# A change to a kernel

A Trainium2 kernel in raw Bass. Each change is traced through the code before it is run; then its result is given, and at the end why.

## The inputs

From the reference program:

~~~python
D_MODEL = 1024
BATCH = 1
SEQ = 256
DEPTH = 1
PLE_DIM = 256
D_FF = 2816
FFN_RES_WEIGHT = 0.5
NORM_EPS = 1e-6
Q_BLOCK = 128
MLA_HEADS = 8
MLA_NOPE = 64
MLA_ROPE = 32
MLA_QK = MLA_NOPE + MLA_ROPE
MLA_V = 64
Q_LORA = 384
KV_LORA = 256
ROPE_BASE = 10000.0
SB_HEADS = 8
SB_HEAD_DIM = 64
SB_WIDTH = SB_HEADS * SB_HEAD_DIM
MLA_WIDTH = MLA_HEADS * MLA_V
COL_CQ = Q_LORA
COL_CKV = KV_LORA
COL_KROPE = MLA_ROPE
COL_SB = 3 * SB_WIDTH
COL_GATES = 2 * D_MODEL
IN_COLS = COL_CQ + COL_CKV + COL_KROPE + COL_SB + COL_GATES
SPLITS = list(np.cumsum([COL_CQ, COL_CKV, COL_KROPE, COL_SB])[:])
DEPTH_2 = 2
N_A_LAYERS = DEPTH_2 // 2
N_B_LAYERS = DEPTH_2 - N_A_LAYERS
N_HEADS = 16
HEAD_DIM = 64
N_KV_GROUPS = 4
HEADS_PER_GROUP = N_HEADS // N_KV_GROUPS
D_FF_2 = 4 * D_MODEL
CONV_WIDTH = 3
CMP_BLOCK = 32
CMP_STRIDE = 16
SEL_BLOCK = 64
SEL_TOP_N = 16
WINDOW = 512
PHI_HIDDEN = 256
N_BUCKETS = 32
MAX_DISTANCE = 128
EPS = 1e-6
NEG_INF = -1e30
FORCED_SCORE = 1e9
def setup_inputs(seed=0):
    out = dict(first_inputs(seed))
    for name, value in second_inputs(seed + 1).items():
        if name != "x":
            out[name + "_2"] = value
    return out
def setup_inputs(seed=0):
    import zlib
    import numpy as np
    out = dict(_drawn_inputs(seed))
    spreads = {}
    factors = {'ffn1_norm': 5.319,
     'mix_norm': 4.787,
     'q_latent_norm': 8.0,
     'kv_latent_norm': 8.0,
     'q_head_norm': 8.0,
     'k_head_norm': 8.0,
     'ffn2_norm': 16.116,
     'ple_norm': 200.0,
     'kv_norm_2': 10.466,
     'cmp_pe_k_2': 200.0,
     'cmp_pe_v_2': 155.781,
     'rel_bias_2': 9.742,
     'norm_mix_2': 3.404,
     'norm_mlp_2': 8.0,
     'p': 5.334,
     'w_ple_gate': 7.445,
     'w_ple_proj': 5.198}
    for name, (base, spread) in spreads.items():
        noise = np.random.default_rng([zlib.crc32(name.encode()), seed]).standard_normal(out[name].shape)
        drawn = base * np.exp(spread * noise) if base else spread * noise
        out[name] = __import__('jax').numpy.asarray(drawn.astype(out[name].dtype))
    for name, factor in factors.items():
        out[name] = (out[name] * factor).astype(out[name].dtype)
    return out
~~~

## The kernel

This version passes the check below. Parts that the changes do not touch are left out, as marked.

~~~python
from contextlib import ExitStack
import numpy as np
import concourse.bass as bass
from concourse import mybir
F32 = mybir.dt.float32
F32R = mybir.dt.float32r
BF16 = mybir.dt.bfloat16
I32 = mybir.dt.int32
ALU = mybir.AluOpType
ACT = mybir.ActivationFunctionType
AX = mybir.AxisListType
P = 128
S = 256
D = 1024
KT = D // P
FF = 2816 // P
MF = 4096 // P // 2
EPS = 1e-6
NEG = -1e30
RING = 3
CH = 2048
HEADS, NOPE, ROPE = 8, 64, 32
QK = NOPE + ROPE
NCMP = S // 16 - 1
NVALID0 = 7
G_HEADS = 16
PAIRS = G_HEADS // 2
LINE = 384
SKEW = LINE + 1
UPDATES = 4
_sizes = [("ffn1", FF + FF // 2), ("latent", 3), ("sb_q", 2), ("sb_k", 2), ("sb_v", 2), ("q_up", 2),
          ("kv_up", 1), ("gates", 8), ("branch", 4), ("w_out", 4), ("ffn2", FF + FF // 2),
          ("ple_gate0", 1), ("ple_proj", 1), ("ple_gate", 3), ("conv_in", 12), ("conv_out", 4), ("mlp0", 2 * MF),
          ("kv_raw", 2), ("k_att", 2), ("nsa_q0", 1), ("nsa_gate", 1), ("nsa_q1", 1), ("phi_k", 2),
          ("nsa_q2", 1), ("phi_v", 2), ("nsa_q3", 1), ("v_att", 2), ("nsa_out", 4), ("mlp1", 2 * MF)]
C, _at = {}, 0
for _name, _n in _sizes:
    C[_name] = _at
    _at += _n
N_CHUNKS = _at
assert N_CHUNKS % RING == 0
NSA_Q = [C[f"nsa_q{j}"] for j in range(4)]
PHI = [C["phi_k"], C["phi_k"] + 1, C["phi_v"], C["phi_v"] + 1]
NSA_Q_BANK = (3, 6, 7, 5)
PHI_BANK = (1, 4)
PLE_GATE = [C["ple_gate0"]] + [C["ple_gate"] + j for j in range(3)]
_pieces = [("ffn1", 4), ("mix", 8), ("c_q", 2), ("c_kv", 1), ("o", 4), ("merged", 4), ("ffn2", 4), ("p", 1),
           ("ple", 8), ("mix0", 4), ("conv", 4), ("mlp0", 4), ("kv", 8), ("mix1", 4), ("blk_k", 1),
           ("blk_v", 1), ("o_nsa", 4), ("mlp1", 4)]
PC, NP, _at = {}, {}, 0
for _name, _n in _pieces:
# ... lines 52 to 60 left out
N_SMALL = _at
# ... lines 62 to 67 left out
N_CONST = _at
ACC, TURN, SUMS = 0, 4, 7
HID = {"ffn1": 0, "ffn2": FF, "mlp0": 2 * FF, "mlp1": 2 * FF + MF}
UPS = {"ffn1": FF, "ffn2": FF, "mlp0": MF, "mlp1": MF}
TILES = {"ffn1": FF, "ffn2": FF, "mlp0": 2 * MF, "mlp1": 2 * MF}
# ... lines 73 to 76 left out
ENDS = {"ffn1": 0, "ffn2": KT - 1}
SLOTS = (2, 0, 1)
DOWN_BANKS = (6, 0, 1, 2, 3, 0, 1, 2)
UPD = {"ffn1": 0, "mix": 8, "ffn2": 12, "ple": 20, "mix0": 24, "mlp0": 28, "kv": 36, "mlp1": 40, "final": 48}
NORMS = ["ffn1", "mix", "c_q", "c_kv", "head", "ffn2", "ple", "mix0", "mlp0", "kv", "mlp1", "final"]
NO = {n: i for i, n in enumerate(NORMS)}
# ... lines 83 to 87 left out
DRAIN = {"latent": 0, "sb": 3, "gates": 7, "conv": 15}
def down_of(stage, i):
    return C[stage] + UPS[stage] + i // 16, i // TILES[stage], i % TILES[stage] == TILES[stage] - 1
class Steps:
    def __init__(self, eng, sem):
        self.eng, self.sem, self.n = eng, sem, 0
    def inc(self, ins):
        ins.then_inc(self.sem, 1)
        self.n = self.n + 1
    def wait(self):
        self.eng.wait_ge(self.sem, self.n)
    def done(self, ins):
        self.inc(ins)
        self.wait()
def program(nc, x_t, p_t, positions, weights, small, consts, rel_bias, bias_rows, bias_skew, out):
    with ExitStack() as ctx:
        def sb(name, shape, dt=F32):
            return ctx.enter_context(nc.sbuf_tensor(name, shape, dt))
        def sem(name):
            return ctx.enter_context(nc.semaphore(name))
        bank = ctx.enter_context(nc.psum_tensor("bank", [P, 8, 512], F32))
# ... lines 109 to 120 left out
        x_f, y_f = sb("x_f", [P, KT, S]), sb("y_f", [P, KT, S])
        blk_k = nc.alloc_sbuf_tensor_at("blk_k", [P, 16, 2, 64], F32R, offset=f_at)
        y_hl = sb("y_hl", [P, KT, 2, S], F32R)
        hidden = nc.alloc_sbuf_tensor_at("hidden", [P, 2 * MF, 2, S], F32R, offset=over)
        second = sb("second", [P, 2, 2, S])
        x_h, x_l = x_hl[:, :, 0, :], x_hl[:, :, 1, :]
        y_h, y_l = y_hl[:, :, 0, :], y_hl[:, :, 1, :]
        blk_v = nc.alloc_sbuf_tensor_at("blk_v", [P, 16, 2, 64], F32R, offset=nc.sbuf_base)
        sq = sb("sq", [P, KT, S])
        hid_f = sb("hid_f", [P, 2, S])
# ... lines 131 to 158 left out
        ab_ready, sum_ready, r_ready, rt_mm, conv_full = (
            sem("ab_ready"), sem("sum_ready"), sem("r_ready"), sem("rt_mm"), sem("conv_full"))
        rope_ang, rope_sin = sem("rope_ang"), sem("rope_sin")
        sv_done, qk_raw, ss_head = sem("sv_done"), sem("qk_raw"), sem("ss_head")
        rq_mm, rq_done = sem("rq_mm"), sem("rq_done")
        r_head, bc_ready, normed, rot_ready, rope_cos, roped = (
            sem("r_head"), sem("bc_ready"), sem("normed"), sem("rot_ready"), sem("rope_cos"), sem("roped"))
        m_scores, m_max, m_exp, m_prob, m_pt, m_ptc, m_pv = (
            sem("m_scores"), sem("m_max"), sem("m_exp"), sem("m_prob"), sem("m_pt"), sem("m_ptc"), sem("m_pv"))
        s_z, s_abs, s_min, s_ln, s_l, s_e, s_x, s_a, s_pv = (
            sem("s_z"), sem("s_abs"), sem("s_min"), sem("s_ln"), sem("s_l"), sem("s_e"), sem("s_x"), sem("s_a"),
            sem("s_pv"))
        merged_done = sem("merged_done")
        ple_sig = sem("ple_sig")
        bias_ready, bias_out, bias_in = sem("bias_ready"), sem("bias_out"), sem("bias_in")
        bias_mm = sem("bias_mm")
        gates_done, ple_raw, g_raw = sem("gates_done"), sem("ple_raw"), sem("g_raw")
        kv_done, blk_ready = sem("kv_done"), sem("blk_ready")
        phi_t = sem("phi_t")
        phi_sig, phi_hid, phi_mm, cmp_done = sem("phi_sig"), sem("phi_hid"), sem("phi_mm"), sem("cmp_done")
        q_done, g_sig = sem("q_done"), sem("g_sig")
        n_rec, n_fac, n_own_done, n_far_done = sem("n_rec"), sem("n_fac"), sem("n_own_done"), sem("n_far_done")
        phi_low, phi_full, g_low = sem("phi_low"), sem("phi_full"), sem("g_low")
        n_near, n_ptx, g_tr, v_done = sem("n_near"), sem("n_ptx"), sem("g_tr"), sem("v_done")
        c_scores, c_sub, c_exp, c_prob, c_pt, c_ptc = (
            sem("c_scores"), sem("c_sub"), sem("c_exp"), sem("c_prob"), sem("c_pt"), sem("c_ptc"))
        n_scores, n_max, n_exp, n_pt, n_ptc, n_ptd, n_pv = (
            sem("n_scores"), sem("n_max"), sem("n_exp"), sem("n_pt"), sem("n_ptc"), sem("n_ptd"),
            sem("n_pv"))
        y_ready, stored = sem("y_ready"), sem("stored")
        def col(name, i=0, n=1):
            return par[:, SM[name] + i:SM[name] + i + n]
        def cst(name, n, i=0):
            return con[:, CN[name] + i:CN[name] + i + n]
        ident = cst("ident", P)
        flat = lambda t: t[:, :, :].rearrange("p a b -> p (a b)")
        x_flat, sq_flat, y_flat = flat(x_f), flat(sq), flat(y_f)
        x_hlf = x_hl[:, :, :, :].rearrange("p a b c -> p (a b c)")
        x_hf, x_lf = x_hlf[:, 0:KT * S], x_hlf[:, KT * S:2 * KT * S]
        by_l = lambda ap: ap.rearrange("p (l n) -> p l n", l=16)
        phi_second, phi_sum = second[0:60, 0, :, :], second[0:60, 1, :, :]
        two = lambda ap: ap.rearrange("p (a b) -> p a b", a=2)
        r_two = r_sb[:, :].rearrange("p (a b) -> p a b", a=1).to_broadcast([P, 2, S])
        m_p = [x_flat[:, 384 * i:384 * i + 384] for i in range(2)]
        m_t = [x_flat[:, 768 + 384 * i:1152 + 384 * i] for i in range(2)]
# ... lines 204 to 215 left out
        n_stat = [stat[:, 32 * i:32 * i + 32].rearrange("p (m q e b) -> p m q e b", m=4, q=2, e=2)
                  for i in range(3)]
        c_p = y_flat[:, 0:1024].rearrange("p (q t g n) -> p q t g n", q=2, t=4, g=4)
        c_t = y_flat[:, 1024:2048]
        c_n = (NVALID0, NCMP)
        cos_part = (v_pad[64:96, :, 0:S], t_ab[64:96, :, :])
# ... lines 222 to 227 left out
        def gate_parts(s):
            both = w_hi[:, s, 0:KT * P].rearrange("p (k b n) -> p k b n", k=KT, b=2)
            return both[:, :, 0, :], both[:, :, 1, :], raw[:, s, 0:KT * 64].rearrange("p (k n) -> p k n", k=KT)
        def n_parts(k):
            t, e = k // 2, k % 2
            far, own = n_far[t % 3][:, 512 * e:512 * e + 512], n_own[t % 3][:, 256 * e:256 * e + 256]
            return far[:, 0:256], far[:, 256:512], own[:, 0:128], own[:, 128:256]
        def n_scaled(eng, t, q):
            ap, n = (n_own[t % 3], 128) if q == 0 else (n_far[t % 3], 256)
            ap = ap.rearrange("p (e b n) -> p e b n", e=2, b=2)
            fac = n_stat[t % 3][:, 3, q, :, :].rearrange("p e (b n) -> p e b n", n=1).to_broadcast([P, 2, 2, n])
            return eng.tensor_tensor(ap, ap, fac, ALU.mult)
# ... lines 240 to 260 left out
        def _(pool):
# ... lines 262 to 267 left out
            def low(stage):
                b = HID[stage]
                for j in range(UPS[stage]):
                    pool.wait_ge(hid_hi, b + j + 1)
                    if stage in ("ffn1", "ffn2"):
                        at, src = slice(j, j + 1), hid_f[:, 0:1, :]
                    else:
                        at, src = slice(2 * j, 2 * j + 2), hid_f[:, :, :]
                    nc.gpsimd.tensor_tensor(hidden[:, at, 1, :], src, hidden[:, at, 0, :].bitcast(F32),
                                            ALU.subtract).then_inc(hid_lo, 1)
# ... lines 278 to 287 left out
            nc.gpsimd.memset(v_pad[:, :, 0:2], 0.0).then_inc(setup, 1)
            pool.wait_ge(bias_ready, 1)
            pool.dma_start(bias_rows.ap(), bias_1d[:, :]).then_inc(bias_out, 16)
            pool.wait_ge(bias_out, 16)
            pool.dma_start(bass.AP(tensor=bias_skew, offset=0, ap=[[P * SKEW, G_HEADS], [SKEW, P], [1, LINE]]),
                           bass.AP(tensor=bias_rows, offset=0, ap=[[LINE, G_HEADS], [0, P], [1, LINE]])
                           ).then_inc(bias_out, 16)
            pool.wait_ge(bias_out, 32)
            pool.wait_ge(m_pv, 2 * HEADS)
            pool.dma_start(heads[:, 0:2, :], p_t).then_inc(p_in, 16)
            pool.wait_ge(p_in, 16)
            low("ffn2")
            low("mlp0")
            pool.wait_ge(chunk_used, C["mlp0"] + 2 * MF)
            toeplitz = bass.AP(tensor=bias_skew, offset=P - 1, ap=[[LINE, P], [P * SKEW, G_HEADS], [1, S]])
            pool.dma_start(gate_or_bias[:, :, :], toeplitz).then_inc(bias_in, 16)
            pool.wait_ge(bias_in, 16)
            pool.wait_ge(op_lo, PC["mix1"] + 1)
            nc.gpsimd.memset(blk_k[:, :, :, 60:64].bitcast(F32), 0.0).then_inc(setup, 1)
            nc.gpsimd.memset(blk_v[:, :, :, 60:64].bitcast(F32), 0.0).then_inc(setup, 1)
            pool.wait_ge(op_lo, PC["blk_v"] + 1)
            nc.gpsimd.memset(y_flat[:, 0:1024], 0.0).then_inc(setup, 1)
            for t in range(PAIRS):
                pool.wait_ge(n_fac, t + 1)
                n_scaled(nc.gpsimd, t, 0).then_inc(n_own_done, 1)
                n_scaled(nc.gpsimd, t, 1).then_inc(n_far_done, 1)
            low("mlp1")
        @block.scalar
        def _(act):
            st = Steps(act, act_step)
            def split(c, s, turn):
                act.wait_ge(raw_landed[s], 16 * turn)
                dst, src = w_hi[:, s, :], raw[:, s, :]
                if c is not None and c == C["nsa_gate"]:
                    dst, src = gate_parts(s)[0], gate_parts(s)[2]
                nc.scalar.activation(dst, src, ACT.Copy).then_inc(hi_split, 1)
            def nxt(c):
                if c + RING < N_CHUNKS:
                    act.wait_ge(chunk_used, c + 1)
                    split(c + RING, c % RING, (c + RING) // RING + 1)
            def nxt_in(c0, j, i, step):
                c = c0 + j
                if isinstance(i, int):
                    nxt(c + i * step)
                    return
                act.wait_ge(chunk_used, i * step + (c + 1))
                split(None, c % RING, i * (step // RING) + (c // RING + 2))
            def hi(dst, src, full_sem=None, full_value=None, free=None):
                if full_sem is not None:
                    act.wait_ge(full_sem, full_value)
                if free is not None:
                    act.wait_ge(chunk_used, free)
                nc.scalar.activation(dst, src, ACT.Copy).then_inc(op_hi, 1)
            def gained_hi(dst, src, name, a, b):
                for t in range(a, b):
                    ins = nc.scalar.activation(dst[:, t - a, :], src[:, t - a, :], ACT.Copy, scale=col(name, t))
                ins.then_inc(op_hi, 1)
            def rsqrt(name, rows=slice(0, P), load=True):
                if load:
                    nc.scalar.preload_act_table_set("natural_log_exp_and_others")
                act.wait_ge(ms_ready, NO[name] + 1)
                st.done(nc.scalar.activation(t_a[rows, :], t_m[rows, :], ACT.Ln))
                nc.scalar.activation(t_exp[rows, :], t_a[rows, :], ACT.Exp, scale=-0.5).then_inc(r0_ready, 1)
# ... lines 351 to 364 left out
            def square(j):
                nc.scalar.activation(sq[:, 2 * j:2 * j + 2, :], h[:, 2 * j:2 * j + 2, :],
                                     ACT.Square).then_inc(sq_ready, 1)
            def norm(name, dst, free=None, chunks=(), last_chunk=None):
                operand(name, dst, free, chunks)
                if last_chunk is not None:
                    nxt(last_chunk)
                rsqrt(name)
            def second_half(stage, n, dst, src):
                nc.scalar.activation(dst, src, ACT.Copy).then_inc(second_out, 1)
# ... lines 375 to 451 left out
            def head_squares(p):
                dst = sq if p < 4 else x_f
                nc.scalar.activation(dst[0:QK, 2 * (p % 4):2 * (p % 4) + 2, :], heads[0:QK, 2 * p:2 * p + 2, :],
                                     ACT.Square).then_inc(sq_ready, 1)
# ... lines 456 to 465 left out
            def m_front(hd):
                act.wait_ge(m_max, hd + 1)
                for q in range(2):
                    c = slice(0, 128) if q == 0 else slice(128, 384)
                    o = 4 * (hd % 2) + q
                    nc.scalar.activation(m_p[hd % 2][:, c], m_p[hd % 2][:, c], ACT.Exp, scale=q_scale[:, q, hd:hd + 1],
                                         bias=stat[:, 8 + o:9 + o], accum_out=stat[:, 16 + o:17 + o]).then_inc(m_exp, 1)
            for hd in range(HEADS + 1):
# ... lines 474 to 489 left out
                if hd >= 2 and hd % 2 == 0:
                    t = hd // 2 - 1
                    act.wait_ge(m_pv, 2 * hd)
                    hi(y_h[:, t:8:4, :], two(bank[:, 4 + t % 2, :]), s_pv, hd)
            nxt(C["gates"] + 7)
            act.wait_ge(drained, DRAIN["gates"] + 8)
# ... lines 496 to 498 left out
            for half in range(2):
                nxt(C["branch"] + 2 * half)
                for j in range(2 * half, 2 * half + 2):
                    hi(x_h[:, 2 * j:2 * j + 2, :], x_f[:, 2 * j:2 * j + 2, :], merged_done, j + 1)
                nxt(C["branch"] + 2 * half + 1)
            w = C["w_out"]
            norm("ffn2", y_h, C["branch"] + 4, (w, w + 1, w + 2), w + 3)
            hi(x_h[:, 0:2, :], heads[:, 0:2, :], p_in, 16)
            ups("ffn2")
            downs("ffn2", "ple", y_h)
# ... lines 509 to 522 left out
            def conv_turn(i):
                nxt_in(c0, 0, i, 3)
                if not isinstance(i, int):
                    nxt_in(c0, 1, i, 3)
                act.wait_ge(conv_full, i + 1)
                nc.scalar.activation(y_h[:, bass.ds(i * 2, 2), :], y_f[:, bass.ds(i * 2, 2), :], ACT.Copy).then_inc(op_hi, 1)
                if isinstance(i, int):
                    nxt_in(c0, 1, i, 3)
                nxt_in(c0, 2, i, 3)
            with act.Fori(0, 3) as i:
                conv_turn(i)
            conv_turn(3)
            w = C["conv_out"]
            norm("mlp0", x_h, w, (w, w + 1, w + 2), w + 3)
            ups("mlp0")
            downs("mlp0", "kv", x_h)
            c = C["kv_raw"]
            nxt(c)
            for j in range(4):
                gained_hi(y_h[:, 2 * j:2 * j + 2, :], h[:, 2 * j:2 * j + 2, :], "mix1", 2 * j, 2 * j + 2)
            nxt(c + 1)
            for j in range(2):
                nxt(C["k_att"] + j)
            hi(blk_k[:, :, 0, 0:60], by_l(y_flat[:, 0:960]), blk_ready, 4)
            nxt(NSA_Q[0])
            act.wait_ge(chunk_used, C["nsa_gate"] + 1)
            nc.scalar.activation(second[0:48, 0, 0, :], bank[64:112, 2, 0:S], ACT.Copy).then_inc(g_low, 1)
            nxt(C["nsa_gate"])
            nxt(NSA_Q[1])
            act.wait_ge(g_tr, 1)
            nc.scalar.activation(nsa_g[:, :, :], bank[:, 5, 0:96].rearrange("p (a b) -> p a b", a=2),
                                 ACT.Sigmoid).then_inc(g_sig, 1)
            nxt(PHI[0])
            hi(blk_v[:, :, 0, 0:60], by_l(y_flat[:, 960:1920]), blk_ready, 8)
            def phi_gate(w):
                act.wait_ge(chunk_used, PHI[2 * w + 1] + 1)
                nc.scalar.activation(phi_second[:, w, :], bank[64:124, PHI_BANK[w], 0:256], ACT.Copy).then_inc(phi_low, 1)
                act.wait_ge(phi_full, w + 1)
                if w == 1:
                    act.wait_ge(phi_hid, 1)
                nc.scalar.activation(t_exp[0:60, :], phi_sum[:, w, :], ACT.Sigmoid).then_inc(phi_sig, 1)
            phi_gate(0)
            nxt(PHI[1])
            nxt(NSA_Q[2])
            nxt(PHI[2])
            phi_gate(1)
            nc.scalar.preload_act_table_set("natural_log_exp_and_others")
            nxt(PHI[3])
            def n_exps(k):
                act.wait_ge(n_max, k + 1)
                ns = n_stat[k // 2 % 3]
                for m, ap in enumerate(n_parts(k)):
                    q, e, b = 1 - m // 2, k % 2, m % 2
                    nc.scalar.activation(ap, ap, ACT.Exp, scale=-1.0, bias=ns[:, 1, q, e, b:b + 1],
                                         accum_out=ns[:, 2, q, e, b:b + 1]).then_inc(n_exp, 1)
            def n_copies(t):
                act.wait_ge(n_pt, 2 * t + 1)
                if t >= 2:
                    act.wait_ge(n_pv, t - 1)
                nc.scalar.activation(nsa_t[:, t % 2, 0, 0:512], bank[:, 5, :], ACT.Copy).then_inc(n_ptc, 1)
                if t % 2 == 0:
                    act.wait_ge(n_pt, 2 * t + 2)
                    nc.scalar.activation(nsa_t[:, t % 2, :, 512:768], two(bank[:, 7, :]), ACT.Copy).then_inc(n_ptx, 1)
            def v_in(w):
                act.wait_ge(chunk_used, C["v_att"] + w + 1)
                for t in range(2):
                    nc.scalar.activation((n_vs, n_vw)[w][:, t, :], bank[:, 6 + w, t * 256:t * 256 + 256], ACT.Copy,
                                         scale=r_tok[:, 0, t:t + 1]).then_inc(v_done, 1)
            nxt(NSA_Q[3])
            n_exps(0)
            n_exps(1)
# ... lines 594 to 602 left out
            nxt(C["v_att"] + 1)
            for t in range(2, PAIRS + 2):
                if t < PAIRS:
                    n_exps(2 * t)
                n_copies(t - 2)
                if t < PAIRS:
                    n_exps(2 * t + 1)
                if t == 2:
                    act.wait_ge(c_pt, 1)
                    nc.scalar.activation(c_t[:, 512:1024], bank[:, 1, :], ACT.Copy).then_inc(c_ptc, 1)
                if t in (5, 7, 9):
                    m = (t - 5) // 2
                    hi(y_h[:, 2 * m:2 * m + 2, :], two(bank[:, m % 2, :]), n_pv, 2 * m + 2)
            hi(y_h[:, 6:8, :], two(bank[:, 1, :]), n_pv, PAIRS)
            w = C["nsa_out"]
            norm("mlp1", x_h, w, (w, w + 1, w + 2), w + 3)
# ... lines 619 to 621 left out
        def _(dve):
            st = Steps(dve, dve_step)
            V = nc.vector
            def split(s, count):
                dve.wait_ge(hi_split, count)
                V.tensor_tensor(w_lo[:, s, :], raw[:, s, :], w_hi[:, s, :].bitcast(F32), ALU.subtract).then_inc(lo_split, 1)
            def nxt(c):
                if c + RING == C["nsa_gate"]:
                    g_hi, g_lo, g_raw_ = gate_parts(c % RING)
                    dve.wait_ge(hi_split, c + RING + 1)
                    V.tensor_tensor(g_lo, g_raw_, g_hi.bitcast(F32), ALU.subtract).then_inc(lo_split, 1)
                elif c + RING < N_CHUNKS:
                    split(c % RING, c + RING + 1)
            def nxt_in(c0, j, i, step):
                if isinstance(i, int):
                    nxt(c0 + j + i * step)
                    return
                split((c0 + j) % RING, i * step + (c0 + j + RING + 1))
            made = [0]
            def lo(dst, src, hi_part):
                made[0] += 1
                dve.wait_ge(op_hi, made[0])
                V.tensor_tensor(dst, src, hi_part.bitcast(F32), ALU.subtract).then_inc(op_lo, 1)
# ... lines 645 to 657 left out
            def gained_lo(dst, src, hi_part, name, a, b):
                made[0] += 1
                dve.wait_ge(op_hi, made[0])
                for t in range(a, b):
                    ins = V.scalar_tensor_tensor(out=dst[:, t - a, :], in0=src[:, t - a, :], scalar=col(name, t),
                                                 in1=hi_part[:, t - a, :].bitcast(F32), op0=ALU.mult,
                                                 op1=ALU.subtract)
                ins.then_inc(op_lo, 1)
            def operand_piece(name, d_h, d_l, j):
                assert made[0] == PC[name] + j
                a = slice(2 * j, 2 * j + 2)
                gained_lo(d_l[:, a, :], h[:, a, :], d_h[:, a, :], name, 2 * j, 2 * j + 2)
            def sum_step(name, j):
                dve.wait_ge(sq_ready, SQ[name] + j + 1)
                st.done(V.tensor_tensor(sq[:, 0:2, :], sq[:, 0:2, :], sq[:, 2 * j:2 * j + 2, :], ALU.add))
                if j == 3:
                    V.tensor_tensor(sq[:, 0, :], sq[:, 0, :], sq[:, 1, :], ALU.add).then_inc(sum_ready, 1)
            def sum_tiles(name):
                for j in range(1, 4):
                    sum_step(name, j)
            def update_piece(scale, j):
                hj = h[:, 2 * j:2 * j + 2, :]
                V.scalar_tensor_tensor(out=hj, in0=two(bank[:, ACC + j, :]), scalar=scale, in1=hj, op0=ALU.mult,
                                       op1=ALU.add).then_inc(h_upd, 1)
            def project_out(stage, following, d_h, d_l):
                c = C[stage]
                for j in range(4):
                    dve.wait_ge(chunk_used, c + j + 1)
                    update_piece(1.0, j)
                    if j >= 1:
                        operand_piece(following, d_h, d_l, j - 1)
                    if j < 3:
                        nxt(c + j)
                operand_piece(following, d_h, d_l, 3)
                sum_tiles(following)
                nxt(c + 3)
            def factor(name, bk=SUMS):
                rsqrt(name, bank[:, bk, 0:S], r_out=r_sb[:, :])
# ... lines 696 to 744 left out
            def angles():
                R = slice(64, 96)
# ... lines 747 to 844 left out
            def gates_in(j):
                dve.wait_ge(chunk_used, C["gates"] + j + 1)
                V.tensor_tensor(gate[:, 2 * j:2 * j + 2, :], two(bank[:, 6 + j % 2, :]), r_two,
                                ALU.mult).then_inc(drained, 1)
                nxt(C["gates"] + j)
            def rope(p):
                y = heads[64:96, 2 * p:2 * p + 2, :]
                dve.wait_ge(rot_ready, p + 1)
                if p >= 1:
                    dve.wait_ge(roped, p)
                b = two(bank[64:96, pair_bank[p], :])
                sin = rope_tab[64:96, 1:2, :].to_broadcast([32, 2, S])
                st.done(V.tensor_tensor(hid_f[64:96, :, :], b, sin, ALU.mult))
                dve.wait_ge(rope_cos, p + 1)
                V.tensor_tensor(y, hid_f[64:96, :, :], cos_part[p % 2], ALU.add).then_inc(roped, 1)
# ... lines 860 to 881 left out
            for hd in range(HEADS + 1):
# ... lines 883 to 928 left out
                if hd >= 2 and hd % 2 == 0:
                    t = hd // 2 - 1
                    lo(y_l[:, t:8:4, :], two(bank[:, 4 + t % 2, :]), y_h[:, t:8:4, :])
            gates_in(7)
            dve.wait_ge(gates_done, 4)
            mla = (hid_f, sq[:, 2:4, :])
            for half in range(2):
# ... lines 936 to 951 left out
                for j in range(2 * half, 2 * half + 2):
                    lo(x_l[:, 2 * j:2 * j + 2, :], x_f[:, 2 * j:2 * j + 2, :], x_h[:, 2 * j:2 * j + 2, :])
                nxt(c + 1)
            project_out("w_out", "ffn2", y_h, y_l)
            factor("ffn2")
            lo(x_l[:, 0:2, :], heads[:, 0:2, :], x_h[:, 0:2, :])
            ups("ffn2")
            downs("ffn2", 0.5, "ple", y_h, y_l)
# ... lines 960 to 1027 left out
            def raw_in(w):
                dve.wait_ge(chunk_used, C["kv_raw"] + w + 1)
                V.tensor_tensor(kv_f[w][:, :, :], two(bank[:, TURN + w, :]), r_two, ALU.mult).then_inc(kv_done, 1)
            def blocks(w, halves):
                dve.wait_ge(kv_done, w + 1)
                pe = col("pe_k" if w == 0 else "pe_v", 0, 16)
                for half in halves:
                    for e in range(2):
                        rows = slice(64 * half, 64 * half + 64)
                        src = kv_f[w][64 * e:64 * e + 64, :, :].rearrange("p a (n l) -> p l a n", l=16)
                        dst = y_flat[rows, 960 * w:960 * w + 960].rearrange("p (l g n) -> p l g n", l=16, g=4)
                        V.tensor_tensor(dst[:, :, e:4:2, :], src[:, :, :, half:half + NCMP],
                                        pe[rows, :].rearrange("p (l a n) -> p l a n", a=1, n=1).to_broadcast(
                                            [64, 16, 2, NCMP]), ALU.add).then_inc(blk_ready, 1)
            def keys_in(w):
                dve.wait_ge(chunk_used, C["k_att"] + w + 1)
                V.tensor_tensor((n_ks, n_kw)[w], two(bank[:, (6, 0)[w], :]), r_two, ALU.mult).then_inc(kv_done, 1)
            for w in range(2):
                raw_in(w)
                nxt(C["kv_raw"] + w)
                for j in range(2 * w, 2 * w + 2):
                    operand_piece("mix1", y_h, y_l, j)
            for w in range(2):
                keys_in(w)
                nxt(C["k_att"] + w)
                blocks(0, (w,))
            dve.wait_ge(rt_mm, 2)
            st.done(V.tensor_copy(r_tok[:, 0, :], bank[:, SUMS, 0:256:128]))
            lo(blk_k[:, :, 1, 0:60], by_l(y_flat[:, 0:960]), blk_k[:, :, 0, 0:60])
            def query(j):
                dve.wait_ge(chunk_used, NSA_Q[j] + 1)
                V.scalar_tensor_tensor(out=n_q[:, 2 * j:2 * j + 2, :], in0=two(bank[:, NSA_Q_BANK[j], :]),
                                       scalar=0.125, in1=r_two, op0=ALU.mult, op1=ALU.mult).then_inc(q_done, 1)
            query(0)
            nxt(NSA_Q[0])
            dve.wait_ge(g_low, 1)
            st.done(V.tensor_tensor(t_a[0:48, :], bank[0:48, 2, 0:S], second[0:48, 0, 0, :], ALU.add))
            V.tensor_tensor(t_a[0:48, :], t_a[0:48, :], r_sb[0:48, :], ALU.mult).then_inc(g_raw, 1)
            nxt(C["nsa_gate"])
            blocks(1, (0,))
            query(1)
            nxt(NSA_Q[1])
            blocks(1, (1,))
            nxt(PHI[0])
            lo(blk_v[:, :, 1, 0:60], by_l(y_flat[:, 960:1920]), blk_v[:, :, 0, 0:60])
            dve.wait_ge(g_sig, 1)
            g0 = nsa_g[:, 0, 0:48:3]
            st.done(V.tensor_scalar(g0, g0, cst("has_any", 1), None, ALU.mult))
            V.memset(mv[:, 1, 0:64], 0.0)
            def phi_silu(w):
                dve.wait_ge(phi_low, w + 1)
                V.tensor_tensor(phi_sum[:, w, :], bank[0:60, PHI_BANK[w], 0:256], phi_second[:, w, :],
                                ALU.add).then_inc(phi_full, 1)
                dve.wait_ge(phi_full, w + 1)
                dve.wait_ge(phi_sig, w + 1)
                V.tensor_tensor(phi_h[:, w, :], phi_sum[:, w, :], t_exp[0:60, :], ALU.mult).then_inc(phi_hid, 1)
            phi_silu(0)
            nxt(PHI[1])
            query(2)
            nxt(NSA_Q[2])
            nxt(PHI[2])
            phi_silu(1)
            nxt(PHI[3])
            dve.wait_ge(bias_in, 16)
            def n_tops(k):
                t, e, ns = k // 2, k % 2, n_stat[k // 2 % 3]
                bias = gate_or_bias[:, NSA_ORDER[k], :]
                dve.wait_ge(n_scores, k + 1)
                if t >= 3:
                    dve.wait_ge(n_pt, 2 * (t - 2))
                a, b = bank[:, 2 + e, :], bank[:, 4, 256 * e:256 * e + 256]
                for m, (dst, src) in enumerate(zip(n_parts(k), (a[:, 0:256], a[:, 256:512], b[:, 0:128],
                                                                b[:, 128:256]))):
                    if m == 2:
                        dve.wait_ge(n_scores, 2 * t + 2)
                    ins = V.tensor_tensor_reduce(dst, src, bias if m < 2 else bias[:, 128:256], -1.0, 3e38,
                                                 ALU.add, ALU.min, ns[:, 1, 1 - m // 2, e, m % 2:m % 2 + 1])
                ins.then_inc(n_max, 1)
            def n_factors(t):
                ns, at = n_stat[t % 3], 3 * NSA_ORDER[2 * t] + 1
                g = nsa_g[:, :, :].rearrange("p q (e x) -> p q e x", e=4)[:, :, 2 * (t // 4):2 * (t // 4) + 2,
                                                                        at % 12:at % 12 + 2]
                dve.wait_ge(n_exp, 8 * t + 8)
                V.reciprocal(ns[:, 3], ns[:, 2]).then_inc(n_rec, 1)
                dve.wait_ge(n_rec, t + 1)
                V.tensor_tensor(ns[:, 3], ns[:, 3], g, ALU.mult).then_inc(n_fac, 1)
            def n_copies(t):
                dve.wait_ge(n_pt, 2 * t + 2)
                if t >= 2:
                    dve.wait_ge(n_pv, t - 1)
                V.tensor_copy(nsa_t[:, t % 2, 1, 0:512], bank[:, 6, :]).then_inc(n_ptd, 1)
                if t % 2 == 1:
                    V.tensor_copy(nsa_t[:, t % 2, :, 512:768], two(bank[:, 7, :])).then_inc(n_ptx, 1)
# ... lines 1121 to 1134 left out
            ins.then_inc(cmp_done, 1)
            nxt(NSA_Q[3])
            n_factors(0)
            c_max, c_sum, c_rec, c_fac = (c_stat[:, m, :, :] for m in range(4))
# ... lines 1139 to 1147 left out
                st.done(V.tensor_reduce(by_head(c_max[:, q, :]), c, AX.X, ALU.max))
                mx = c_max[:, q, :].rearrange("p (t g n) -> p t g n", t=4, n=1).to_broadcast([P, 4, 4, c_n[q]])
                V.tensor_tensor(c, c, mx, ALU.subtract).then_inc(c_sub, 1)
            n_tops(2)
            n_tops(3)
            dve.wait_ge(c_exp, 2)
            for q in range(2):
                c = c_p[:, q, :, :, 0:c_n[q]]
                st.done(V.tensor_reduce(by_head(c_sum[:, q, :]), c, AX.X, ALU.add))
            st.done(V.reciprocal(c_rec, c_sum))
            for q in range(2):
                g0 = nsa_g[:, q, 0:48:3].rearrange("p (g t) -> p t g", g=4)
                st.done(V.tensor_tensor(by_head(c_fac[:, q, :]), by_head(c_rec[:, q, :]), g0, ALU.mult))
                c = c_p[:, q, :, :, 0:c_n[q]]
                fac = c_fac[:, q, :].rearrange("p (t g n) -> p t g n", t=4, n=1).to_broadcast([P, 4, 4, c_n[q]])
                V.tensor_tensor(c, c, fac, ALU.mult).then_inc(c_prob, 1)
            nxt(C["v_att"])
            for t in range(2, PAIRS + 2):
                if t < PAIRS:
                    n_tops(2 * t)
                if t - 1 < PAIRS:
                    n_factors(t - 1)
                if t < PAIRS:
                    n_tops(2 * t + 1)
                n_copies(t - 2)
                if t == 2:
                    dve.wait_ge(c_pt, 1)
                    V.tensor_copy(c_t[:, 0:512], bank[:, 0, :]).then_inc(c_ptc, 1)
                if t == PAIRS:
                    nxt(C["v_att"] + 1)
                if t in (5, 7, 9):
                    m = (t - 5) // 2
                    lo(y_l[:, 2 * m:2 * m + 2, :], two(bank[:, m % 2, :]), y_h[:, 2 * m:2 * m + 2, :])
            lo(y_l[:, 6:8, :], two(bank[:, 1, :]), y_h[:, 6:8, :])
            project_out("nsa_out", "mlp1", x_h, x_l)
            factor("mlp1")
            st.done(V.tensor_tensor(t_b[:, :], r_sb[:, :], r_sb[:, :], ALU.mult))
            ups("mlp1")
            downs("mlp1", 1.0, "final", None, None)
            factor("final")
            for t in range(KT):
                ins = V.scalar_tensor_tensor(out=x_f[:, t, :], in0=h[:, t, :], scalar=col("final", t),
                                             in1=r_sb[:, :], op0=ALU.mult, op1=ALU.mult)
                if t % 2 == 1:
                    ins.then_inc(y_ready, 1)
        @block.tensor
        def _(pe):
            mm = nc.tensor.matmul
            def product(out_, s, c, m, x, start, stop, **kw):
                mm(out_, w_hi[:, s, c:c + m], x[:, 0, :], start=start, stop=False, **kw)
                mm(out_, w_hi[:, s, c:c + m], x[:, 1, :], start=False, stop=False, **kw)
                return mm(out_, w_lo[:, s, c:c + m], x[:, 0, :], start=False, stop=stop, **kw)
            def wide(out_, s, c, m, x, start, stop):
                kw = dict(skip_group_check=True)
                mm(out_, w_hi[:, s, c:c + m], x, start=start, stop=False, **kw)
                return mm(out_[:, 0:S], w_lo[:, s, c:c + m], x[:, 0, :], start=False, stop=stop, **kw)
            def arrived(count):
                pe.wait_ge(lo_split, count)
# ... lines 1206 to 1253 left out
            def sum_squares(count, bk=SUMS, tile=0):
                pe.wait_ge(sum_ready, count)
                mm(bank[:, bk, 0:S], ones[:, :], sq[:, tile, :], start=True, stop=True).then_inc(ss_ready, 1)
            def transposed_factors(c, *srcs):
                pe.wait_ge(r_ready, c)
                for n, src in enumerate(srcs):
                    for t in range(2):
                        ins = nc.tensor.transpose(bank[:, SUMS, 256 * n + P * t:256 * n + P * t + P],
                                                  src[:, P * t:P * t + P], ident)
                ins.then_inc(rt_mm, 1)
# ... lines 1264 to 1289 left out
            def project(name, banks, x, piece, waits=None):
                for j, bk in enumerate(banks):
                    c = C[name] + j
                    arrived(c + 1)
                    if waits is not None and waits[j] is not None:
                        pe.wait_ge(drained, waits[j])
                    pair(c % RING, bk, x, piece if j == 0 else None).then_inc(chunk_used, 1)
# ... lines 1297 to 1337 left out
            def gate_unit(u, ks=range(KT)):
                j, t = u // 2, u % 2
                c = C["gates"] + j
                if t == 0:
                    arrived(c + 1)
                    if j >= 2:
                        pe.wait_ge(drained, DRAIN["gates"] + j - 1)
                for k in ks:
                    last = product(bank[:, 6 + j % 2, t * S:(t + 1) * S], c % RING, k * 256 + t * P, P, x_hl[:, k, :, :], k == 0, k == KT - 1)
                if t == 1 and k == KT - 1:
                    last.then_inc(chunk_used, 1)
# ... lines 1349 to 1357 left out
            def rotate(p):
                pe.wait_ge(normed, p + 1)
                mm(bank[64:96, pair_bank[p], :], con[64:96, CN["rot"]:CN["rot"] + 32],
                   heads[64:96, 2 * p:2 * p + 2, :].rearrange("p a b -> p (a b)"), start=True,
                   stop=True).then_inc(rot_ready, 1)
# ... lines 1363 to 1370 left out
            def key_factors(p):
                for e in range(2):
                    hd = 2 * p + e
                    row = con[0:16, CN["ident"] + hd:CN["ident"] + hd + 1].to_broadcast([16, QK])
                    ins = mm(bank[0:QK, pair_bank[p], e * S:e * S + S], row, t_b[0:16, :], start=True, stop=True)
                ins.then_inc(bc_ready, 1)
# ... lines 1377 to 1475 left out
            pair(c % RING, TURN + 1, x_hl).then_inc(chunk_used, 1)
            project("k_att", [6, 0], x_hl, None)
            transposed_factors(2, r_sb)
            T = nc.tensor.transpose
            kw = dict(skip_group_check=True)
            def query(j):
                c = NSA_Q[j]
                arrived(c + 1)
                pair(c % RING, NSA_Q_BANK[j], y_hl, "mix1" if j == 0 else None).then_inc(chunk_used, 1)
            def n_score(t):
                if t >= 1:
                    pe.wait_ge(n_max, 2 * t)
                j = t // 4
                def piece(e, o, tok, keys):
                    r = slice(64 * e, 64 * e + 64)
                    return mm(o, n_q[r, t, tok], heads[r, keys[0], keys[1]], start=True, stop=True, **kw)
                q0, q1 = slice(0, 128), slice(128, 256)
                sel, win = (8 + j, slice(0, 256)), (10 + j, slice(0, 256))
                near = (slice(8 + j, 12, 2), slice(0, 128))
                piece(0, bank[:, 4, 0:256], q0, near).then_inc(n_near, 1)
                piece(1, bank[:, 3, 0:256], q1, sel)
                piece(0, bank[:, 2, 0:256], q1, sel)
                piece(1, bank[:, 3, 256:512], q1, win)
                piece(0, bank[:, 2, 256:512], q1, win).then_inc(n_scores, 1)
                pe.wait_ge(n_near, t + 1)
                piece(1, bank[:, 4, 256:512], q0, near).then_inc(n_scores, 1)
            def n_turn(t):
                for e in range(2):
                    (s1, w1, s0, w0) = n_parts(2 * t + e)
                    pe.wait_ge(n_far_done, t + 1)
                    pe.wait_ge(n_own_done, t + 1)
                    if t >= 1:
                        pe.wait_ge((n_ptc, n_ptd)[e], t)
                        pe.wait_ge(n_ptx, t)
                    a, b = bank[:, 5 + e, :], bank[:, 7, 256 * e:256 * e + 256]
                    T(a[:, 0:128], s0, ident)
                    T(a[:, 128:256], s1[:, 0:128], ident)
                    T(a[:, 256:384], w0, ident)
                    T(a[:, 384:512], w1[:, 0:128], ident)
                    T(b[:, 0:128], s1[:, 128:256], ident)
                    T(b[:, 128:256], w1[:, 128:256], ident).then_inc(n_pt, 1)
            def n_out(t):
                pe.wait_ge(n_ptc, t + 1)
                pe.wait_ge(n_ptd, t + 1)
                pe.wait_ge(n_ptx, t + 1)
                if t >= 4 and t % 2 == 0:
                    pe.wait_ge(op_lo, PC["o_nsa"] + t // 2 - 1)
                for part in range(5):
                    for e in range(2):
                        grp = 2 * (t // 4) + e
                        cols, own = slice(64 * grp, 64 * grp + 64), slice(32 * grp, 32 * grp + NCMP)
                        nt = nsa_t[:, t % 2, e, :]
                        o = bank[64 * e:64 * e + 64, t // 2 % 2, (t % 2) * S:(t % 2) * S + S]
# ... lines 1529 to 1554 left out
            def compress(w):
                pe.wait_ge(op_lo, PC["blk_k"] + w + 1)
                for half in range(2):
                    c = PHI[2 * w + half]
                    arrived(c + 1)
                    for l in range(8):
                        o = bank[:, PHI_BANK[w], 0:256]
                        both = (blk_k, blk_v)[w][:, 8 * half + l, :, :].rearrange("p a b -> p (a b)")
                        wh, wl = (t[:, c % RING, l * 256:l * 256 + 256] for t in (w_hi, w_lo))
                        mm(o, both, wh, start=half == 0 and l == 0, stop=False)
                        last = mm(o, both, wl, start=False, stop=half == 1 and l == 7)
                    last.then_inc(chunk_used, 1)
# ... lines 1567 to 1593 left out
            def value(w):
                c = C["v_att"] + w
                arrived(c + 1)
                tokens(c % RING, lambda t: bank[:, 6 + w, t * 256:t * 256 + 256], 256, range(KT), x_hl, 0, True,
                       True).then_inc(chunk_used, 1)
# ... lines 1599 to 1609 left out
            value(1)
            for t in range(2, PAIRS + 3):
                if t < PAIRS:
                    n_score(t)
                if t == 2:
                    pe.wait_ge(v_done, 4)
                if t - 2 < PAIRS:
                    n_turn(t - 2)
                if t == 2:
                    for q in range(2):
                        pe.wait_ge(c_prob, q + 1)
                        for i in range(4):
                            at = (i % 2) * S + q * P
                            ins = T(bank[:, i // 2, at:at + P],
                                    y_flat[:, 512 * q + 128 * i:512 * q + 128 * i + 128], ident)
                    ins.then_inc(c_pt, 1)
                if t == 3:
# ... lines 1627 to 1633 left out
NSA_ORDER = [(2 * (t // 4) + e) * 4 + t % 4 for t in range(8) for e in range(2)]
def make_constants():
    c = np.zeros((P, N_CONST), np.float32)
    def put(name, a, row=0):
        c[row:row + a.shape[0], CN[name]:CN[name] + a.shape[1]] = a
# ... lines 1639 to 1665 left out
    def add(a):
        a = a.reshape(P, -1)
        n = -(-a.shape[1] // CH) * CH
        a = np.concatenate([a, np.zeros((P, n - a.shape[1]), np.float32)], 1)
        chunks.extend(a[:, k:k + CH] for k in range(0, n, CH))
    def rows(a, kt=None):
        return a.reshape(-1, P, a.shape[1]).transpose(1, 0, 2)
    def pairs(a):
        for n in range(0, a.shape[1], 256):
            add(rows(a[:, n:n + 256]))
    def down(w_out):
        n = w_out.shape[0] // P
        add(w_out.reshape(n, P, KT, P).transpose(1, 2, 0, 3))
    def ffn(w_in, w_out):
        n = FF * P
        for f in range(FF):
            add(rows(np.concatenate([w_in[:, f * P:f * P + P], w_in[:, n + f * P:n + f * P + P]], 1)))
        down(w_out)
    def mlp(w1, w2):
        for j in range(MF):
            add(rows(w1[:, 256 * j:256 * j + 256]))
        down(w2)
# ... lines 1688 to 1741 left out
    def put(name, a):
        s[:a.shape[0], SM[name]:SM[name] + a.shape[1]] = a
# ... lines 1744 to 1755 left out
def kernel(**inputs):
# ... lines 1757 to 1770 left out
    aps = {k: nc.dram_tensor(k, a.shape, mybir.dt.from_np(a.dtype), kind="ExternalInput").ap()
           for k, a in arrays.items()}
    bias_rows = nc.dram_tensor("bias_rows", (16, 384), F32)
    bias_skew = nc.dram_tensor("bias_skew", (G_HEADS, P * SKEW), F32)
    out = nc.dram_tensor("out_t", (P, KT, S), F32, kind="ExternalOutput").ap()
# ... lines 1776 to 1780 left out
~~~

## The check

Each version is built for the chip and then run in the instruction-level simulator with its race detector on. The run must end, and the outputs must be finite and agree with the reference within bounds. A version can fail by a data race, a semaphore race, a deadlock, NaN or inf, wrong values, a read of memory that it has not written, or a refusal by the build. The simulator fills memory that was never written with NaN and refuses most reads of bytes that still belong to an earlier tile.

## Change 1, to the kernel above

~~~diff
--- before.py
+++ after.py
@@ -307,7 +307,7 @@
             nc.gpsimd.memset(blk_v[:, :, :, 60:64].bitcast(F32), 0.0).then_inc(setup, 1)
             pool.wait_ge(op_lo, PC["blk_v"] + 1)
             nc.gpsimd.memset(y_flat[:, 0:1024], 0.0).then_inc(setup, 1)
-            for t in range(PAIRS):
+            for t in range(PAIRS - 1):
                 pool.wait_ge(n_fac, t + 1)
                 n_scaled(nc.gpsimd, t, 0).then_inc(n_own_done, 1)
                 n_scaled(nc.gpsimd, t, 1).then_inc(n_far_done, 1)
@@ -543,17 +543,17 @@
             nxt(c + 1)
             for j in range(2):
                 nxt(C["k_att"] + j)
-            hi(blk_k[:, :, 0, 0:60], by_l(y_flat[:, 0:960]), blk_ready, 4)
+            hi(blk_k[:, :, 0, 0:60], by_l(y_flat[:, 0:960]), blk_ready, 6)
             nxt(NSA_Q[0])
             act.wait_ge(chunk_used, C["nsa_gate"] + 1)
             nc.scalar.activation(second[0:48, 0, 0, :], bank[64:112, 2, 0:S], ACT.Copy).then_inc(g_low, 1)
+            hi(blk_v[:, :, 0, 0:60], by_l(y_flat[:, 960:1920]), blk_ready, 8)
             nxt(C["nsa_gate"])
             nxt(NSA_Q[1])
             act.wait_ge(g_tr, 1)
             nc.scalar.activation(nsa_g[:, :, :], bank[:, 5, 0:96].rearrange("p (a b) -> p a b", a=2),
                                  ACT.Sigmoid).then_inc(g_sig, 1)
             nxt(PHI[0])
-            hi(blk_v[:, :, 0, 0:60], by_l(y_flat[:, 960:1920]), blk_ready, 8)
             def phi_gate(w):
                 act.wait_ge(chunk_used, PHI[2 * w + 1] + 1)
                 nc.scalar.activation(phi_second[:, w, :], bank[64:124, PHI_BANK[w], 0:256], ACT.Copy).then_inc(phi_low, 1)
@@ -561,8 +561,8 @@
                 if w == 1:
                     act.wait_ge(phi_hid, 1)
                 nc.scalar.activation(t_exp[0:60, :], phi_sum[:, w, :], ACT.Sigmoid).then_inc(phi_sig, 1)
+            nxt(PHI[1])
             phi_gate(0)
-            nxt(PHI[1])
             nxt(NSA_Q[2])
             nxt(PHI[2])
             phi_gate(1)
@@ -1047,29 +1047,32 @@
                 nxt(C["kv_raw"] + w)
                 for j in range(2 * w, 2 * w + 2):
                     operand_piece("mix1", y_h, y_l, j)
-            for w in range(2):
-                keys_in(w)
-                nxt(C["k_att"] + w)
-                blocks(0, (w,))
+            keys_in(0)
+            nxt(C["k_att"])
+            blocks(0, (0,))
+            blocks(1, (0,))
+            keys_in(1)
+            nxt(C["k_att"] + 1)
+            blocks(0, (1,))
             dve.wait_ge(rt_mm, 2)
             st.done(V.tensor_copy(r_tok[:, 0, :], bank[:, SUMS, 0:256:128]))
+            blocks(1, (1,))
             lo(blk_k[:, :, 1, 0:60], by_l(y_flat[:, 0:960]), blk_k[:, :, 0, 0:60])
             def query(j):
                 dve.wait_ge(chunk_used, NSA_Q[j] + 1)
                 V.scalar_tensor_tensor(out=n_q[:, 2 * j:2 * j + 2, :], in0=two(bank[:, NSA_Q_BANK[j], :]),
                                        scalar=0.125, in1=r_two, op0=ALU.mult, op1=ALU.mult).then_inc(q_done, 1)
+            nxt(NSA_Q[0])
             query(0)
-            nxt(NSA_Q[0])
             dve.wait_ge(g_low, 1)
             st.done(V.tensor_tensor(t_a[0:48, :], bank[0:48, 2, 0:S], second[0:48, 0, 0, :], ALU.add))
             V.tensor_tensor(t_a[0:48, :], t_a[0:48, :], r_sb[0:48, :], ALU.mult).then_inc(g_raw, 1)
             nxt(C["nsa_gate"])
-            blocks(1, (0,))
             query(1)
+            lo(blk_v[:, :, 1, 0:60], by_l(y_flat[:, 960:1920]), blk_v[:, :, 0, 0:60])
             nxt(NSA_Q[1])
-            blocks(1, (1,))
             nxt(PHI[0])
-            lo(blk_v[:, :, 1, 0:60], by_l(y_flat[:, 960:1920]), blk_v[:, :, 0, 0:60])
+            nxt(PHI[1])
             dve.wait_ge(g_sig, 1)
             g0 = nsa_g[:, 0, 0:48:3]
             st.done(V.tensor_scalar(g0, g0, cst("has_any", 1), None, ALU.mult))
@@ -1082,7 +1085,6 @@
                 dve.wait_ge(phi_sig, w + 1)
                 V.tensor_tensor(phi_h[:, w, :], phi_sum[:, w, :], t_exp[0:60, :], ALU.mult).then_inc(phi_hid, 1)
             phi_silu(0)
-            nxt(PHI[1])
             query(2)
             nxt(NSA_Q[2])
             nxt(PHI[2])
@@ -1167,13 +1169,17 @@
                     n_tops(2 * t)
                 if t - 1 < PAIRS:
                     n_factors(t - 1)
+                if t == PAIRS:
+                    dve.wait_ge(n_fac, PAIRS)
+                    n_scaled(V, PAIRS - 1, 0).then_inc(n_own_done, 1)
+                    n_scaled(V, PAIRS - 1, 1).then_inc(n_far_done, 1)
                 if t < PAIRS:
                     n_tops(2 * t + 1)
                 n_copies(t - 2)
                 if t == 2:
                     dve.wait_ge(c_pt, 1)
                     V.tensor_copy(c_t[:, 0:512], bank[:, 0, :]).then_inc(c_ptc, 1)
-                if t == PAIRS:
+                if t == PAIRS + 1:
                     nxt(C["v_att"] + 1)
                 if t in (5, 7, 9):
                     m = (t - 5) // 2
~~~

### Trace

1. The diff, hunk by hunk.
 - Pool loop: `range(PAIRS)` becomes `range(PAIRS - 1)`, so Pool scales t = 0..6. Touches `n_own`, `n_far`, `n_own_done`, `n_far_done`.
 - ACT: the `blk_k` high part waits `blk_ready` 6 instead of 4. The `blk_v` high part moves up behind `g_low`.
 - ACT: `nxt(PHI[1])` goes ahead of `phi_gate(0)`.
 - DVE: the four `blocks` calls run as (0,0), (1,0), (0,1), (1,1), around `keys_in`. `nxt(NSA_Q[0])` precedes `query(0)`. The low part of `blk_v` goes behind `query(1)`. `nxt(PHI[1])` moves above the `g_sig` wait.
 - DVE: at t == PAIRS it runs `n_scaled(V, 7, ...)` after a wait on `n_fac` 8, incrementing `n_own_done` and `n_far_done`.
 - DVE: `nxt(C["v_att"] + 1)` moves from t = 8 to t = 9.

2. `blk_ready` counts. Each `blocks` call with one half makes two increments. The new order reaches 2 after (0,0), 4 after (1,0), 6 after (0,1), 8 after (1,1). Does 6 cover both writes of `y_flat[:, 0:960]`? They are increments 1, 2, 5 and 6, all from DVE, so yes. The `blk_v` wait of 8 covers 3, 4, 7 and 8. `blocks(1, (0,))` waits `kv_done` 2, and both `raw_in` calls come earlier.

3. Operand order. `op_hi` and `op_lo` are counted by position. ACT still issues `blk_k` before `blk_v`, and DVE's `lo` calls keep that order. Pool's `memset(y_flat[:, 0:1024])` waits `PC["blk_v"] + 1`, which comes after both low parts have read `y_flat`. `blk_v` is allocated at the base where `sq` follows, 16·2·64·4 = 8192 bytes against 8·256·4 = 8192. ACT writes it only after `blk_ready` 8, which follows `raw_in`, whose `r_two` needed the finished square sum. The alias holds.

4. Chunk order. Number the chunks from `kv_raw`: kv_raw 0–1, k_att 2–3, q0 4, gate 5, q1 6, phi_k 7–8, q2 9, phi_v 10–11, q3 12, v_att 13–14. DVE's `nxt` order is 2, 3, 4, 5, 6, 7, 8, 9 both before and after, so `lo_split` still counts by chunk. ACT keeps 2..9 too.

5. Does an earlier `nxt` deadlock?
 - DVE `nxt(4)` needs ACT's split of chunk 7. ACT reaches it after the `blk_k` high part (`blk_ready` 6, already issued by DVE) and `chunk_used` for q0, whose low half came from `nxt(1)`.
 - ACT's `blk_v` high part needs `blk_ready` 8, which DVE issues before it waits for any `op_hi` of blk_k.
 - DVE `nxt(8)` needs ACT past `g_tr`, `nxt(7)` and chunk 8 used. `g_raw` is already issued. Chunk 8 needs `compress(0)`, whose low parts (chunks 7 and 8, `nxt(4)` and `nxt(5)`) and `op_lo` of blk_k precede.
 No cycle among the printed waits.

6. PSUM reuse. q1 uses bank 6, which `keys_in(0)` drains. `arrived(7)` comes from `nxt(3)`, after both `keys_in`. q2 uses bank 7, which the `r_tok` copy reads; chunk 9's low part comes from `nxt(6)`, after that copy. q3 uses bank 5; chunk 12 comes from `nxt(9)`, after the `g_sig` wait. Reading bank 3 after `nxt(4)` exposes only chunk 7, which goes to bank 1. `second[0:48, 0, 0, :]` is rewritten by `phi_gate(0)` only after `g_tr`, hence after DVE's read.

7. DVE quadrants. `blocks` with e != half has two SBUF inputs starting in different quadrants. The Trainium skill's VectorE page holds an instruction whose first SBUF input starts in another quadrant than the last one read. After (0,0) with e = 1 (start 64), the new neighbour is (1,0) with e = 0 (start 0), which is held. After (1,0) with e = 1, `keys_in(1)` reads `r_two` from partition 0 and is held. In half 1, e = 1 follows e = 0 with start 64 against 0, again held. The moved neighbours expose no pair.

8. The last scaling. On DVE, `n_scaled(V, 7, q)` is an in-place SBUF multiply with a broadcast factor, which is legal there. `n_factors(7)` runs just above at t = 8 (t - 1 = 7), and `dve.wait_ge(n_fac, PAIRS)` orders the factor write. The buffers are index 7 % 3 = 1. Their previous reader, `n_turn(4)`, is covered by `n_tops`' wait `n_pt` 2·(7-2) = 10. The data of pair 7 is properly prepared.

9. The counters of pair 7. PE's `n_turn(t)` waits `n_far_done` and `n_own_done` at t + 1. Before, all eight increments came from Pool in sequence. Now Pool makes 1..7 and DVE makes one more. Can DVE's increment arrive before Pool's seventh? That requires `n_scaled(V, 7)` to be independent of Pool's t = 6.
 - Pool's t = 6 starts at `n_fac` 7, from `n_factors(6)` at DVE trip t = 7. DVE then runs `n_tops(15)` and `n_copies(5)`, then trip 8.
 - `n_copies(5)` waits `n_pt` 12, i.e. `n_turn(5)`, which needs `n_far_done` 6: Pool's t = 5 only. Its `n_pv` 4 reaches no further.
 - `n_factors(7)` waits `n_exp` 64, from ACT's `n_exps(14)` and `n_exps(15)`. Those need `n_max` 15 and 16, thus `n_score(7)`. Between them ACT's `n_copies(5)` needs `n_pt` 11, `n_turn(5)` again.
 - PE issues `n_score(7)` in trip 7, before `n_turn(6)` in trip 8.
 - The only link to pair 6 is `n_copies(6)` with `n_pt` 14, and it stands after the new `n_scaled` lines.
 Nothing orders DVE's increment after Pool's t = 6, nor after PE's waits for 7.

10. Consequence at the middle value. `n_turn(6)` waits for 7 on both semaphores. Pool's 0..5 give 6; the seventh can be Pool's pair 6 or DVE's pair 7. In the second case PE transposes `n_far[0]` and `n_own[0]` while Pool may still be scaling them. The wait is therefore ambiguous on the dependency graph, whichever engine is quicker. Comparison with `n_ptx`, also incremented by two engines: DVE's copy at t = 1 waits `n_pt` 4, set by `n_turn(1)`, which itself waited `n_ptx` 1, so those alternate in a fixed order. The new pair has no such link.

11. The remaining hunk. `nxt(C["v_att"] + 1)` at t = 9 delays chunk 17, which only `nsa_out` uses after the loop, and `project_out`'s first `nxt` still follows it. It closes.

12. Weighing. `n_out`, `pair`, `ups`, `downs` and parts of PE's stream are left out; none of them can add a DVE wait between the printed trip-8 lines, because the DVE lines of that loop are printed. The moves around `blocks` and the splits hold. The forecast is a semaphore race on `n_own_done` and `n_far_done` at PE's wait for 7, with the data race on pair 6's buffers as its consequence.

Verdict before the run: it fails with a semaphore race (chance of passing: 8 in 100).

### Result

The version failed with a semaphore race.

~~~text
SemaphoreRace: DVE (I-4261) increments semaphore 187:n_far_done from 7 to 8 and is not ordered after PE (I-11176)'s wait for it >= 7, which can be met by Pool (I-307) (incremented it to 7) and also by this update: on hardware the wait may pass after either.
~~~

## Trying a fix

Step 9 found it, and step 10 its effect: DVE's 7-to-8 update of n_far_done is unordered with PE's wait >= 7, met by Pool's seventh. n_own_done has the same slip. DVE must wait for Pool's seven increments on both semaphores before scaling pair 7.

~~~diff
--- before.py
+++ after.py
@@ -1172,4 +1172,6 @@
                 if t == PAIRS:
                     dve.wait_ge(n_fac, PAIRS)
+                    dve.wait_ge(n_own_done, PAIRS - 1)
+                    dve.wait_ge(n_far_done, PAIRS - 1)
                     n_scaled(V, PAIRS - 1, 0).then_inc(n_own_done, 1)
                     n_scaled(V, PAIRS - 1, 1).then_inc(n_far_done, 1)
~~~

Only Pool makes increments 1 to 7, so both new waits put DVE's eighth after every increment that PE's wait for 7 counts, and pair 6 is then scaled. No cycle arises: Pool's last trip needs n_fac 7, which DVE issued one trip earlier. The counts still end at 8. What remains is a fault hidden behind the first, in the moved splits or in buffers aliased by left-out lines, which looks unlikely. Chance of passing: 90 in 100.

The patched version passed the check.

The pass confirms that waiting for Pool's seventh increment on both semaphores before DVE's eighth closes the race, with no deadlock; the patched version was not run on a chip. The patch cures the fault, since PE's wait for 7 can no longer be met without Pool's pair 6. It gives up the overlap of DVE's pair 7 with Pool's pair 6, though their buffers differ. No run tested either wait alone.

## Why change 1 failed

The deciding rule is the message's: a wait must not be one that an unordered increment can meet in place of one that the wait counted. An increment that the wait did not count is safe when it is ordered after the wait, or after the increments that the wait counted. Before the change Pool's single loop made all eight increments in order.

On a chip the values could come out wrong: the Trainium skill's architecture page says that engines synchronize only through semaphores, and here PE could transpose pair 6 before or while Pool scales it (not run).

The trace in hindsight. Steps 9 and 10 decided it and hold. Step 9 omits the `lo` that DVE also runs in trip 7, whose `op_hi` wait leads to ACT's `n_pv` 4 and so no further than the rest, and step 12 lists `n_out` as left out although its opening waits are printed. That the patched version passes with the block moves, the earlier `nxt` calls and the late `v_att` split kept settles steps 2 to 6 and 11 for the simulator only. Step 12 named the left-out lines, and its forecast of the race did not rest on them; step 5 looked for a cycle among the printed waits only.

To carry over. When the last trip of a loop moves to another engine but keeps counting on the same semaphore, check for each earlier wait whether the new engine's increment is ordered after it or after the increments it counts; if not, let the new engine wait for those increments, or give the moved trip a separate semaphore where the overlap should stay.
